# A change to a kernel

A Trainium2 kernel in raw Bass. Each change is traced through the code before it is run; then its result is given, and at the end why.

## The inputs

From the reference program:

~~~python
D_MODEL = 1024
BATCH = 1
SEQ = 256
DEPTH = 1
HEAD_DIM = 64
SWA_HEADS = 8
SWA_KV_HEADS = 2
SWA_WINDOW = 128
SWA_BLOCK = 128
RNN_WIDTH = D_MODEL
RNN_BLOCKS = 16
RNN_BLOCK_WIDTH = RNN_WIDTH // RNN_BLOCKS
RNN_CONV = 4
RGLRU_C = 8.0
MOBA_HEADS = 8
MOBA_BLOCK = 256
MOBA_TOPK = 3
NUM_BUCKETS = 32
MAX_DISTANCE = 2048
D_FF = 2816
FFN_CONV = 3
RMS_EPS = 1e-6
NEG_INF = -1e30
N_BRANCH = 3
SWA_Q = SWA_HEADS * HEAD_DIM
SWA_KV = SWA_KV_HEADS * HEAD_DIM
MOBA_W = MOBA_HEADS * HEAD_DIM
IN_WIDTHS = (SWA_Q, SWA_KV, SWA_KV, RNN_WIDTH, RNN_WIDTH, MOBA_W, MOBA_W, MOBA_W, N_BRANCH * D_MODEL)
IN_OFFSETS = tuple(sum(IN_WIDTHS[:i + 1]) for i in range(len(IN_WIDTHS) - 1))
D_IN = sum(IN_WIDTHS)
D_MIX = SWA_Q + RNN_WIDTH + MOBA_W
DEPTH_2 = 2
MEM_LEN = 256
CONV_D = D_MODEL
CONV_K = 31
N_HEADS = 8
V_DIM = 2 * HEAD_DIM
QK_D = N_HEADS * 2 * HEAD_DIM
ATTN_D = N_HEADS * V_DIM
Q_BLOCK = 128
N_BUCKETS = 32
MAX_DISTANCE_2 = 128
POOL_WINDOWS = (2, 4, 8, 16)
X_HEADS = 4
def setup_inputs(seed=0):
    out = dict(first_inputs(seed))
    for name, value in second_inputs(seed + 1).items():
        if name != "x":
            out[name + "_2"] = value
    return out
def setup_inputs(seed=0):
    import zlib
    import numpy as np
    out = dict(_drawn_inputs(seed))
    spreads = {}
    factors = {'norm_mix': 5.022,
     'norm_ffn': 2.702,
     'qnorm_a': 8.0,
     'knorm_a': 8.0,
     'sinks': 8.0,
     'rnn_conv_b': 7.56,
     'rnn_gate_a_b': 8.0,
     'rnn_gate_x_b': 8.0,
     'qnorm_c': 8.0,
     'knorm_c': 8.0,
     'ffn_conv_b': 6.599,
     'conv_dw_b_2': 2.894,
     'conv_ln_b_2': 6.385,
     'attn_lam_2': 5.036}
    for name, (base, spread) in spreads.items():
        noise = np.random.default_rng([zlib.crc32(name.encode()), seed]).standard_normal(out[name].shape)
        drawn = base * np.exp(spread * noise) if base else spread * noise
        out[name] = __import__('jax').numpy.asarray(drawn.astype(out[name].dtype))
    for name, factor in factors.items():
        out[name] = (out[name] * factor).astype(out[name].dtype)
    return out
~~~

## The kernel

This version passes the check below. Parts that the changes do not touch are left out, as marked.

~~~python
import math
from contextlib import ExitStack
import concourse.bass as bass
from concourse import mybir
F32 = mybir.dt.float32
F32R = mybir.dt.float32r
ALU = mybir.AluOpType
ACT = mybir.ActivationFunctionType
AX_X = mybir.AxisListType.X
P = 128
T = 256
TT = T // P
D = 1024
NF = D // P
# ... lines 15 to 37 left out
def _layout():
    def tile(parts):
        base = sum(n for n, _ in ROW_TILES)
        at = 0
# ... lines 42 to 51 left out
    for l in range(LAYERS):
        tile([(f"norm{l}", 64), (f"dw_b{l}", 8), (f"ln_g{l}", 8), (f"ln_b{l}", 8), (f"pscale{l}", 8),
# ... lines 54 to 60 left out
def plan(stop=None):
    S = []
# ... lines 63 to 71 left out
    def add(kind, **k):
        S.append((kind, k))
    def gemm(w, col, kts, x, evac, ft0=0, form="F", cols=COLS, side=(), src=None, **k):
# ... lines 75 to 78 left out
        for j in range(n):
# ... lines 80 to 82 left out
            u["turn_h"] = turns_of_h.pop(j, None)
# ... lines 84 to 87 left out
            S.extend(row_next)
            row_next.clear()
        S.extend(held)
        held.clear()
        row_next.extend(row_due)
        row_due.clear()
        add(evac, **p)
        return p
    def new_stat():
        stat[0] += 1
        return stat[0]
    def order():
        seen, last, splits, raw = {}, None, [], []
        for kind, k in S:
            if k.get("s") is not None and k["s"] not in seen:
                seen[k["s"]] = last
                last = k["s"]
        for kind, k in S:
            if kind == "unit":
                k["m"] = len(splits)
                splits.append(k)
        for kind, k in S:
            if kind == "mod":
                k["raw"] = len(raw)
                raw.append(k)
            elif kind == "presplit" or (kind == "unit" and k["m"] + AHEAD < len(splits)):
                u = splits[k["m"] if kind == "presplit" else k["m"] + AHEAD]
                u["raw"] = len(raw)
                raw.append(u)
        return S, splits, raw, seen
    def split(buf, gen, src, fts=NF, ft0=0, **k):
        for f in range(fts):
            add("split", buf=buf, gen=gen, src=src, f=f, ft0=ft0, after=readers.get(buf), v=xv[0], **k)
    def spread(main, slots, evac_first=lambda kind, k: False, late=False):
        n = sum(kind == "unit" for kind, _ in main)
        out, seen, put = [], 0, 0
        for i, step in enumerate(main):
            out.append(step)
            seen += step[0] == "unit"
            following = main[i + 1] if i + 1 < len(main) else ("unit", {})
            if step[0] == "unit" and evac_first(*following):
                continue
            if late and following[0] != "unit":
                continue
            while put < len(slots) * seen // n:
                out += slots[put]
                put += 1
        return out
    def collect(fn):
        mark = len(S)
        fn()
        got = S[mark:]
        del S[mark:]
        return got
    def flush_residual():
        for k in pending:
            for p in range(4):
                add("scaled_y", p=p, **k)
                add("residual", p=p, **k)
        pending.clear()
    def x_stats(key):
        flush_residual()
        s = new_stat()
        for p in range(4):
            add("square", key=key, src="x", p=p, v=xv[0])
        add("stat", key=key, s=s)
        add("rstd", key=key, s=s, out="RX")
    def enter(key, name, at_):
        res = pending.pop()
        if res["form"] == "gate_mod":
            add("warm", n=10)
            for p in range(4):
                add("residual", p=p, **res)
                for f in (2 * p, 2 * p + 1):
                    add("split", buf="H", gen=key, src="x", f=f, ft0=0, after=readers.get("H"), v=xv[0], col=(name, at_))
                add("square", key=key, src="x", p=p, v=xv[0])
            s = new_stat()
            held.extend([("stat", dict(key=key, s=s)), ("rstd", dict(key=key, s=s, out="RX"))])
            return
        s = new_stat()
# ... lines 168 to 183 stand in the diff
        for f in range(4):
            add("turn_h", f=f, s=s if f == 3 else None, **k)
        for p in range(4):
            if p == 2:
                add("update_x", p=2, **res)
                add("update_x", p=3, **res)
            for f in (2 * p, 2 * p + 1):
                add("split", f=f, **h)
        turns_of_h[0] = [None, None, dict(k, f=4), dict(k, f=5)]
        turns_of_h[1] = [dict(k, f=6), dict(k, f=7), None, None]
        add("x_rstd_tok", key=key, v=xv[0])
        add("row_wide", key=key)
        row_due.append(("x_row", dict(key=key, s=s)))
    def attention(cfg, n):
        slots, subln = [], []
        if cfg in ("swa", "moba"):
            for i in range(n + 1):
                here, before = dict(cfg=cfg, i=i), dict(cfg=cfg, i=i - 1)
                slots += [([("scores", here)] if i < n else []) + ([("turn", dict(before, m=0))] if i else []),
                          ([("softmax", here)] if i < n else []) + ([("turn", dict(before, m=1))] if i else []),
                          [("pv", before)] if i else []]
            return slots
        for i in range(n + 1):
            here, before = dict(cfg=cfg, i=i), dict(cfg=cfg, i=i - 1)
            if i < n:
                slots.append([("scores", here)])
            if i:
                slots += [[("turn", dict(before, m=m))] for m in range(2 if cfg in ("swa", "moba") else 1)]
                slots[-1] += subln
            slots.append(([("softmax", here)] if i < n else []) + ([("pv", before)] if i else []))
            if i and cfg[:4] == "diff":
                subln = [("subln", dict(before, s=new_stat()))] if i % 2 == 0 else []
                slots.append([] if i < n else subln)
        return slots
    def done(tag):
        return stop == tag
    def residual(key, form, **k):
        xv[0] += 1
        pending.append(dict(key=key, form=form, v=xv[0], **k))
    add("setup")
    def mod_tensor(n, s):
        u = dict(n=len(units), w="w_mod", col=n * P, at=n, s=s, by="tensor", src="mod")
        units.append(u)
        return "mod", u
    def mod_vector(n, s, at_):
        steps_ = []
        for half in range(2):
            u = dict(n=len(units), w="w_mod", col=n * COLS, kt0=UNIT_KT * half, nkt=UNIT_KT, cols=COLS, half=half,
                     turn=turns[0], by="vector", src=None)
            units.append(u)
            steps_.append(("mod", u))
        steps_.append(("mod_col", dict(turn=turns[0], at=at_, s=s)))
        turns[0] += 1
        return steps_
    turns = [0]
    initial = new_stat()
    on_pe = [mod_tensor(n, initial) for n in range(6)]
    first_mods, behind = [], []
    for n in range(3, NF):
        first, second, sums = mod_vector(n, initial, 2 * n)
        first_mods += [first, on_pe.pop(0), second] + behind
        behind = [sums]
    first_mods += on_pe + behind + [("mod_sum", dict(first=0, count=2 * NF, s=initial))]
    S += first_mods[:8]
    add("params", part=0)
    add("turn_x")
    for p in range(4):
        add("square", key="b1x", src="x", p=p, v=0)
    add("x_stat")
    add("log_exp")
    add("x_rstd")
    S += first_mods[8:16]
    add("bias")
    S += first_mods[16:-1]
    for m in range(AHEAD):
        add("presplit", m=m)
    S += first_mods[-1:]
    add("adapt", key="b1h", rstd="b1x", shift=0, scale=1, norm="norm_mix", after=None, v=0)
    def z1(name, j, evac, form="F", cols=COLS, **k):
        gemm("w_in", W_IN_1[name][0] + j * COLS, NF, ("H", "b1h"), evac, form=form, cols=cols, **k)
    waiting, normed = [], []
    def qk_units(name, n, dst, gain):
        for j in range(n):
# ... lines 267 to 272 left out
            if name == "ka":
                gemm("w_in", W_IN_1["ka"][0], NF, ("H", "b1h"), "evac_qk", src="dup", **k)
# ... lines 275 to 294 left out
    def branch(b, gens):
        row, kts, ft0, gate = {"oa": (0, 4, 0, 0), "ob": (512, 8, 0, 1), "oc": (1536, 4, 4, 2)}[gens]
        for c in range(4):
            gemm("w_in", W_IN_1["g"][0] + gate * D + c * COLS, NF, ("H", "b1h"), "evac_gate", scaled=False, ft=2 * c)
# ... lines 299 to 309 left out
    def inputs_swa():
        qk_units("qa", 2, "qa", 0)
        qk_units("ka", 1, "ka", 1)
        gemm("w_in", W_IN_1["va"][0], NF, ("H", "b1h"), "evac_v1", form="T", cols=128, dst="va", c0=0)
# ... lines 314 to 322 left out
    def merge_b():
        split("G", "ob", "XC", half=True)
        branch(1, "ob")
    def mod_slots(chunks):
        slots, behind = [], []
        for n in chunks:
            s = new_stat()
            first, second, sums = mod_vector(n, s, 0)
            slots += [[first], [second] + behind]
            behind = [sums, ("mod_sum", dict(first=2 * n, count=2, s=s))]
        return slots + [behind]
# ... lines 334 to 339 left out
    def oa_part():
        split("G", "oa", "qa", fts=4)
# ... lines 342 to 348 left out
    def merge_c():
        split("G", "oc", "qc", fts=4, ft0=4)
# ... lines 351 to 356 left out
    split("H", "b1m", "MG", mg=("b1", 2), half=True)
    for c in range(4):
        gemm("w_out", c * COLS, NF, ("H", "b1m"), "evac_y", ft=2 * c, sq=None, yk="b1r")
# ... lines 360 to 363 left out
    add("adapt", key="b1g", rstd="b1f", shift=3, scale=4, norm="norm_ffn", after=readers["H"], v=xv[0])
    add("pads_f1")
    for j in range(11):
        gemm("w_up", j * COLS, NF, ("H", "b1g"), "evac_up1", j=j, val=0)
        gemm("w_up", DFF + j * COLS, NF, ("H", "b1g"), "evac_up1", j=j, val=1)
# ... lines 369 to 381 left out
    def ffn(l, i):
        key = f"l{l}f{i}"
        enter(key, f"norm{l}", (0, 6)[i] * 8)
        for j in range(11):
            gemm("w1", j * COLS, NF, ("H", key), "evac_ffn_gate", l=l, i=i, j=j)
            gemm("w3", j * COLS, NF, ("H", key), "evac_ffn_val", l=l, i=i, j=j)
# ... lines 388 to 396 left out
            gemm("w2", c * COLS, 22, ("HID", key), "evac_ytok", form="T", c=c, yk=key, l=l, i=i)
        add("y_rstd", key=key, half=True)
        residual(key, "normed", half=True)
    def z2(l, name, j, evac, form="F", **k):
        gemm("w_in_2", W_IN_2[name] + j * COLS, NF, ("H", f"l{l}m"), evac, form=form, l=l, **k)
    def mixer(l):
        key = f"l{l}m"
        enter(key, f"norm{l}", 16)
        add("pads2", l=l, hid_unit=readers["HID"])
        def glu(js):
            for j in js:
                z2(l, "gt", j, "evac_gate", scaled=True, ft=2 * j)
                z2(l, "a", j, "evac_glu", ft=2 * j)
        def keys_values():
            for j in range(4):
                z2(l, "k", j, "evac_scaled", dst="k", ft=2 * j, by=1.0)
            add("hankel", which=2, l=l, after=("unit", readers["HID"]))
            for j in range(4):
                z2(l, "v", j, "evac_v2", form="T", dst="v", c0=j * COLS)
            z2(l, "q", 0, "evac_scaled", dst="q", ft=0, by=HD ** -0.5)
        def queries_pool():
            after = readers.get("G")
            def inputs(j):
                z2(l, "pool", j, "evac_v2", form="T", cols=2 * COLS, dst="pt", c0=j * COLS)
            def query(j):
                z2(l, "q", j, "evac_scaled", dst="q", ft=2 * j, by=HD ** -0.5)
            def window(g):
                add("window", l=l, g=g, gen=key + "p", after=after, s=new_stat())
            inputs(2)
            query(1)
            window(3)
            inputs(0)
            window(2)
            query(2)
            window(1)
            query(3)
            window(0)
            for g in (3, 2, 1, 0):
                gemm("pool_w", 0, 2, ("G", key + "p"), "evac_pool_w", ft0=2 * g, l=l, g=g)
            merge(0, 8, "pool_o", "q", True)
        def merge(b, gate, w, gen, first):
            for c in range(4):
                z2(l, "gates", gate + c, "evac_gate", scaled=True, ft=2 * c)
                gemm(w, c * COLS, NF, ("G", key + gen), "evac_branch", l=l, ft=2 * c, first_branch=first, mg=(key, b))
        def merge_attention():
            split("G", key + "a", "q")
            merge(1, 4, "attn_o", "a", False)
        def conv(features):
            return [[("conv31", dict(l=l, f=f, part=part))] for f in features for part in range(CONV_PARTS)]
        glu((0,))
        main = collect(lambda: (glu((1, 2, 3)), keys_values()))
        main += spread(collect(queries_pool), attention(f"diff{l}", 8),
                       lambda kind, k: kind == "evac_scaled" and k["dst"] == "q" and k["ft"] == 6)
        last = collect(merge_attention)
        half = 1 + [i for i, (kind, _) in enumerate(last) if kind == "evac_branch"][0]
        S.extend(spread(main + last[:half], conv(range(0, NF, 2))))
        add("gain", key=key, l=l, row=3, tile="m", after=("turned", f"diff{l}", 7, 0))
        norm = [[("cln_mean", dict(l=l, s=new_stat()))], [("cln_var", dict(l=l, s=new_stat()))]]
        norm += [[("cln_out", dict(l=l, p=p))] for p in range(4)]
        S.extend(spread(last[half:], norm))
        split("G", key + "c", "TMP", half=True)
        merge(2, 0, "conv_pw", "c", False)
        add("log_exp")
        split("H", key + "o", "MG", mg=(key, 2), half=True)
        mem = f"l{l}cm"
        add("mem_load", l=l, after=("split", "H", key + "o", 7))
        for c in range(4):
            start = len(S)
            gemm("w_out_2", c * COLS, NF, ("H", key + "o"), "evac_ytok", form="T", c=c, yk=key, l=l)
            if c in (1, 2):
                first = next(i for i in range(start, len(S)) if S[i][0] == "unit")
                S.insert(first + 1 if c == 2 else len(S), ("mem_turn", dict(l=l, half=c - 1)))
            if c == 2:
                split("M", mem, "memf", col=(f"memn{l}", 0))
                for p in range(4):
                    add("square", key=mem, src="memf", p=p, v=0)
        add("y_rstd", key=key, half=False)
        s = new_stat()
        add("stat", key=mem, s=s)
        add("rstd", key=mem, s=s, out="RM")
# ... lines 477 to 488 stand in the diff
            gemm("xattn_kv", D + j * COLS, NF, ("M", mem), "evac_v2", form="T", l=l, dst="xv", c0=j * COLS)
        def queries(j):
            gemm("xattn_q", j * COLS, NF, ("H", key), "evac_scaled", l=l, dst="xq", ft=2 * j, by=(D // 4) ** -0.5)
        add("gain", key=key, l=l, row=5, tile="c", after=("unit", readers["M"]))
        queries(0)
        heads = attention(f"cross{l}", 4)
        main = collect(lambda: [(values(i), queries(i + 1)) for i in range(3)])
        S.extend(spread(main, heads[:7]))
        S.extend(heads[7] + heads[8] + heads[9] + heads[10])
        values(3)
        for steps_ in heads[11:]:
            S.extend(steps_)
        split("H", key + "o", "xq")
        for c in range(4):
            gemm("xattn_o", c * COLS, NF, ("H", key + "o"), "evac_ytok", form="T", c=c, yk=key, l=l)
        add("y_rstd", key=key, half=False)
        residual(key, "normed", half=False)
    for l in range(LAYERS):
        ffn(l, 0)
        if done(f"f{l}0"):
            break
        mixer(l)
        if done(f"m{l}"):
            break
        cross(l)
        if done(f"c{l}"):
            break
        ffn(l, 1)
        if done(f"f{l}1"):
            break
    res = pending.pop()
    for p in range(4):
        add("update_x", p=p, **res)
    return order()
def build(nc, a, out, scratch, marks, final, stop=None):
    steps, splits, raws, stat_before = plan(stop)
    ctx = ExitStack()
    sb = lambda name, shape, dt=F32: ctx.enter_context(nc.sbuf_tensor(name, shape, dt))
    RAWB = sb("raw_weights", [P, RAW, UNIT_KT, COLS])
    sb("spacing", [P, 16])
    WH, WL = sb("weights_hi", [P, SPLIT, UNIT_KT, COLS], F32R), sb("weights_lo", [P, SPLIT, UNIT_KT, COLS], F32R)
    X, Y = sb("x_res", [P, NF, T]), sb("y", [P, NF, T])
    SQ = sb("squares", [P, NF, T])
    RX, RY, RQ = sb("rstd_x", [P, T]), sb("rstd_y", [P, T]), sb("rstd_q", [P, 2, T])
    RT = sb("rstd_tok", [P, TT])
    ASQ = sb("small_squares", [P, 2, 2, T])
    CT = sb("param_cols", [P, NCOLS])
    HALFB = sb("half_gate_bias", [P, 2 * NF])
    MODC = sb("mod_cols", [P, 48])
    ACC = sb("mod_partial", [P, 2, COLS])
    CC, SP4, QG = sb("silu_c", [P, NF]), sb("softplus4", [P, NF]), sb("qk_gains", [P, 4])
    ONES, IDENT, FLIP, HEADS = (sb(n, [P, P]) for n in ("ones", "ident", "flip", "headsum"))
    EPS = sb("eps", [P, 4])
    LAM, SINK = sb("neg_lam", [P, LAYERS]), sb("neg_sinks", [P, 8])
    SX, SY, SS = sb("x_sums", [P, TT]), sb("y_sums", [P, TT, 4]), sb("y_sum", [P, TT])
    RYT = sb("rstd_y_tok", [P, TT])
    NM, DEN, RD, ES = sb("neg_max", [P, 4]), sb("den", [P, 4]), sb("rden", [P, 4]), sb("sink_exp", [P, 4])
    HH, HL = sb("h_hi", [P, NF, T], F32R), sb("h_lo", [P, NF, T], F32R)
    def overlay(**shapes):
        with ExitStack() as c:
            return {n: c.enter_context(nc.sbuf_tensor(n, *(s if isinstance(s, tuple) else (s,)), F32)
                                       if not isinstance(s, tuple) else nc.sbuf_tensor(n, s[0], s[1]))
                    for n, s in shapes.items()}
    R = F32R
    o_set = overlay(rows=[P, len(ROW_TILES), P], xtok=[P, TT, D], onehot=[33, 3, LINE], relb=[33, 24],
                    lines=[8, 3, LINE], lamb=[P, LAYERS * 4 * HD], lamp=[P, LAYERS * 2, HD], lams=[P, LAYERS * 2],
                    spt=[P, 6, NF], sgc=[P, NF], sinks_in=[P, 8], c_cols=[P, NF])
    o_b1 = overlay(gh=([P, NF, T], R), gl=([P, NF, T], R), qa=[P, 4, T], ka=[P, 2, T], va=[P, TT, 128],
                   qc=[P, 4, T], kc=[P, 4, T], vc=[P, TT, 512], hank1=[P, 8, T], e1=[P, 2, 2, 2, T], pt1=[P, 768],
                   xr=[P, NF, RNN_K - 1 + T], xc=[P, NF, T], s_all=[P, NF, T], rg=[P, 2, 2, T],
                   gt1=[P, 2, 2, T], bd=[P, NF, 2, P])
    o_f1 = overlay(hidh=([P, 22, T], R), hidl=([P, 22, T], R), up=[P, 2, 2, T + FFN_K - 1], uc=[P, 2, 2, 2, T],
                   fe1=[P, 2, T], hf1=[P, 2, 2, T])
    o_f2 = overlay(hidh2=([P, 22, T], R), hidl2=([P, 22, T], R), fa=[P, 2, 2, T], fe=[P, 2, 2, T], fb=[P, 2, T],
                   hf=[P, 2, 2, T], gain_f=[P, D])
    o_m = overlay(gh2=([P, NF, T], R), gl2=([P, NF, T], R), q=[P, NF, T], k=[P, NF, T], v=[P, TT, D],
                  hank2=[P, 8, T], e2=[P, 2, 2, T], pt2=[P, 384], zp=[P, NF, CONV_K - 1 + T],
                  pu=[P, NF, T], tmp2=[P, NF, T], gt2=[P, 2, 2, T], bt2=[P, 2, T],
                  win=[P, 4, T + P])
    o_c = overlay(mh=([P, NF, T], R), ml=([P, NF, T], R), xq=[P, NF, T], xk=[P, NF, T], xv=[P, TT, D],
# ... lines 569 to 580 left out
    PB = ctx.enter_context(nc.psum_tensor("misc_ps", [P, 4, 512], F32))
# ... lines 582 to 586 left out
    names = [f"raw_landed{i}" for i in range(RAW)] + [
# ... lines 588 to 590 left out
        "vec_split", "act_conv", "vec_conv", "hidden_rest", "vec_mod", "c_in", "rows_in2", "act_gelu", "vec_gelu", "pe_mod", "act_setup", "vec_setup",
        "pe_setup", "pool_setup"]
    sems = {n: ctx.enter_context(nc.semaphore(n)) for n in names}
# ... lines 594 to 601 left out
    def at(*reached):
        assert reached in marks or not final, reached
        return marks.get(reached, (None, 1))[1]
# ... lines 605 to 608 left out
    XBUF = {"H": (HH, HL), "M": (o_c["mh"], o_c["ml"])}
# ... lines 610 to 654 left out
    def source(k):
        if k["src"] == "MG":
            return MGS["b1" if k["mg"][0] == "b1" else "m"][:, k["f"], :]
        if k["src"] == "turned":
            return PB[:, k["f"] % 4, 0:T]
        return BUF[k["src"]][:, k["f"], :]
    def ready_of(k):
        src, f, gen = k["src"], k["f"], k["gen"]
        return {"x": ("x", k["v"], f // 2), "turned": ("h_turned", gen, f), "qa": ("o", "swa", f), "qc": ("o", "moba", f), "XC": ("ob", f),
# ... lines 664 to 681 left out
    def _(sp):
# ... lines 683 to 689 left out
        for l in range(LAYERS):
            src |= {f"norm{l}": a["norm_g_2"][l], f"dw_b{l}": a["conv_dw_b_2"][l], f"ln_g{l}": a["conv_ln_g_2"][l],
# ... lines 692 to 703 left out
                    ap = src[name]
                    first = used.get(name, 0)
                    used[name] = first + n
                    flat = bass.AP(tensor=ap.tensor, offset=ap.offset + first * P, ap=[[P, n], [1, P]])
                    sp.dma_start(o_set["rows"][at_:at_ + n, i, :], flat).then_inc(sems[sem], 16)
                    up(sem, mark, by=16)
        for u in raws:
            r = u["raw"]
            if r == RAW:
                sp.dma_start(IDENT[:], a["ident"]).then_inc(sems["ident_in"], 16)
                up("ident_in", ("ident",), by=16)
                load_rows((0,), "rows_in", ("rows",))
                sp.dma_start(o_set["xtok"][:], a["x"][0].rearrange("(t p) d -> p t d", p=P)).then_inc(sems["x_in"], 16)
                up("x_in", ("xtok",), by=16)
                sp.dma_start(FLIP[:], a["flip"]).then_inc(sems["consts_in"], 16)
                up("consts_in", by=16)
                sp.dma_start(HEADS[:], a["headsum"]).then_inc(sems["consts_in"], 16)
                up("consts_in", ("consts",), by=16)
            if r == 2 * NF + 3:
                load_rows(range(1, len(ROW_TILES)), "rows_in2", ("rows2",))
            if r >= RAW:
                sp.wait_ge(*done(("free", r - RAW)))
            w = W_DRAM[u["w"]](u).rearrange("(k p) n -> p k n", p=P)
            if u["src"] == "mod":
                sp.dma_start(mod_raw(r), w[:, :, u["col"]:u["col"] + P]).then_inc(sems[f"raw_landed{r % RAW}"], 16)
                up(f"raw_landed{r % RAW}", ("landed", r), by=16)
                continue
            w = w[:, u["kt0"]:u["kt0"] + u["nkt"], :]
            dst = RAWB[:, r % RAW, 0:u["nkt"], :] if u["src"] == "dup" else unit_of(RAWB, r % RAW, u)
            sem = f"raw_landed{r % RAW}"
            if u["src"] == "dup":
                for g in range(4):
                    c = u["col"] + (g // 2) * HD
                    sp.dma_start(dst[:, :, g * HD:(g + 1) * HD], w[:, :, c:c + HD]).then_inc(sems[sem], 16)
                    up(sem, ("landed", r), by=16)
            else:
                sp.dma_start(dst, w[:, :, u["col"]:u["col"] + u["cols"]]).then_inc(sems[sem], 16)
                up(sem, ("landed", r), by=16)
        for p in range(4):
            s = slice(p * COLS, (p + 1) * COLS)
            sp.wait_ge(sems["vec_norm"], at("x", last_x, p))
            sp.dma_start(out[0].rearrange("(t p) d -> p t d", p=P)[:, :, s], XT[:, :, s]).then_inc(sems["y_out"], 16)
            up("y_out", by=16)
        sp.wait_ge(sems["y_out"], count["y_out"])
    @block.tensor
    def _(pe):
        state = dict(att=None, scores=None)
        def stat_free(s):
            if stat_before.get(s) is not None:
                pe.wait_ge(*done(("stat_read", stat_before[s])))
        def pe_turned(k):
            f = k["f"]
            pe.wait_ge(sems["vec_norm"], at("x", k["v"], f // 2))
            if f >= 4:
                pe.wait_ge(sems["vec_split"], at("split", "H", k["key"], f - 4))
            for t in range(TT):
                mm = pe.transpose(PB[:, f % 4, t * P:(t + 1) * P], XT[:, t, f * P:(f + 1) * P], IDENT[:])
            mm.then_inc(sems["pe_norm"], 1)
            up("pe_norm", ("h_turned", k["key"], f))
        def pe_warm(k):
            if state["att"] is not None:
                pe.wait_ge(sems["vec_attn"], at("o_raw", *state["att"]))
                if state["att"][0][:4] == "diff":
                    pe.wait_ge(sems["act_attn"], at("o_sq", *state["att"]))
            for i in range(k["n"]):
                pe.matmul(TURN[:, 0:P], ONES[:], IDENT[:], start=True, stop=True)
        def pe_turn_h(k):
            if state["att"] is not None:
                pe.wait_ge(sems["vec_attn"], at("o_raw", *state["att"]))
            if k["f"] == 3:
                stat_free(k["s"])
            pe_turned(k)
        def pe_x_tok(k):
            pe.wait_ge(sems["vec_norm"], at("x", k["v"], 3))
            if k["t"]:
                pe.wait_ge(sems["act_norm"], at("x_tok", k["t"] - 1))
            for f in range(NF):
                mm = pe.transpose(PBF[:, f * P:(f + 1) * P], X[:, f, k["t"] * P:(k["t"] + 1) * P], IDENT[:])
            mm.then_inc(sems["pe_norm"], 1)
            up("pe_norm", ("x_tok_ps", k["t"]))
        def pe_x_row(k):
            stat_free(k["s"])
            pe.wait_ge(sems["vec_norm"], at("row_wide", k["key"]))
            for t in range(TT):
                mm = pe.matmul(STAT[:, t * P:(t + 1) * P], ROWS[:, t, :], IDENT[:], start=True, stop=True)
            mm.then_inc(sems["pe_norm"], 1)
            up("pe_norm", ("stat", k["s"]))
        def pe_unit(u):
            xh, xl = xbuf(*u["x"])
            m = u["m"] % SPLIT
            pe.wait_ge(sems["weights_rest"], at("rest", u["m"]))
            if u["first"]:
                if u["pair"] >= 2:
                    pe.wait_ge(*done(("evac", u["pair"] - 2)))
                else:
                    pe.wait_ge(sems["vec_setup"], at("x", 0, 3))
            ps = GP[:, u["pair"] % 2, :, :]
            tiles = u["cols"] // P if u["form"] == "F" else TT
            if u["last"] and u.get("c") == 3:
                for c in range(TT):
                    for kt in range(u["nkt"]):
                        f = u["ft0"] + u["kt0"] + kt
                        pe.wait_ge(*done(("split", *u["x"], f)))
                        for n, (w, x) in enumerate(((WH, xh), (WH, xl), (WL, xh))):
                            mm = pe.matmul(ps[:, c, 0:u["cols"]], x[:, f, c * P:(c + 1) * P], unit_of(w, m, u)[:, kt, :],
                                           start=False, stop=kt == u["nkt"] - 1 and n == 2)
                    mm.then_inc(sems["gemm_done"], 1)
                    up("gemm_done", ("tile", u["pair"], c))
                mark(("unit", u["n"]), "gemm_done")
                return
            for kt in range(u["nkt"]):
                if u["turn_h"] is not None and u["turn_h"][kt] is not None:
                    pe_turned(u["turn_h"][kt])
                for c in range(tiles):
                    f = u["ft0"] + u["kt0"] + kt
                    if c == 0:
                        pe.wait_ge(*done(("split", *u["x"], f)))
                    for n, (w, x) in enumerate(((WH, xh), (WH, xl), (WL, xh))):
                        start = u["first"] and kt == 0 and n == 0
                        stop_ = u["last"] and kt == u["nkt"] - 1 and n == 2
                        if u["form"] == "F":
                            mm = pe.matmul(ps[:, c, 0:T], w[:, m, kt, c * P:(c + 1) * P], x[:, f, :],
                                           start=start, stop=stop_)
                        else:
                            mm = pe.matmul(ps[:, c, 0:u["cols"]], x[:, f, c * P:(c + 1) * P],
                                           unit_of(w, m, u)[:, kt, :], start=start, stop=stop_)
            mm.then_inc(sems["gemm_done"], 1)
            up("gemm_done", ("unit", u["n"]))
        def pe_window(k):
            ps, u, g = STAT.rearrange("p (a t) -> p a t", a=2), BUF["pt"], k["g"]
            stat_free(k["s"])
            pe.wait_ge(*done(("tm", "pt", k["l"], g * COLS)))
            pe.wait_ge(sems["windows_in"], at("win", k["l"]))
            for i in range(2):
                f = 2 * g + i
                pe.matmul(ps[:, i, 0:T], u[:, 0, f * P:(f + 1) * P], o_m["win"][:, g, 0:T], start=True, stop=False)
                mm = pe.matmul(ps[:, i, P:T], u[:, 1, f * P:(f + 1) * P], o_m["win"][:, g, T:T + P], start=False, stop=True)
            mm.then_inc(sems["pe_norm"], 1)
            up("pe_norm", ("stat", k["s"]))
        def pe_params(k):
            if k["part"] == 0:
                pe.wait_ge(sems["ident_in"], at("ident"))
                pe.wait_ge(sems["rows_in"], at("rows"))
            else:
                pe.wait_ge(sems["rows_in2"], at("rows2"))
                pe.wait_ge(sems["act_setup"], at("lines_read"))
            for i in ((0,) if k["part"] == 0 else range(1, len(ROW_TILES))):
                n = ROW_TILES[i][0]
                t = pe.transpose(PBF[:, i * P:i * P + n], o_set["rows"][0:n, i, :], IDENT[0:n, 0:n])
            t.then_inc(sems["pe_setup"], 1)
            up("pe_setup", ("rows_T", k["part"]))
        def pe_turn_x(k):
            pe.wait_ge(sems["x_in"], at("xtok"))
            for f in range(NF):
                for t in range(TT):
                    mm = pe.transpose(GPF[:, f * T + t * P:f * T + (t + 1) * P], o_set["xtok"][:, t, f * P:(f + 1) * P],
                                      IDENT[:])
            mm.then_inc(sems["pe_setup"], 1)
            up("pe_setup", ("x_T",))
        def pe_mod(u):
            if u["by"] == "vector":
                return
            pe.wait_ge(*done(("landed", u["raw"])))
            pe.wait_ge(sems["vec_setup"], at("cc"))
            stat_free(u["s"])
            for kt in range(NF):
# ... lines 870 to 934 left out
                pe.wait_ge(sems["vec_norm"], at("qk", "qa" if k["cfg"] == "swa" else "qc", k["i"] // 2 * 2))
                pe.wait_ge(sems["vec_norm"], at("qk", "ka", 0))
# ... lines 937 to 954 left out
        def pe_turn(k):
# ... lines 956 to 968 left out
            up("pe_attn", ("turned", k["cfg"], k["i"], m))
# ... lines 970 to 1029 left out
                pe.wait_ge(sems["vec_norm"], at("memf", f"l{k['l']}", 0))
# ... lines 1031 to 1037 left out
        parts = dict(unit=pe_unit, warm=pe_warm, window=pe_window, params=pe_params, turn_x=pe_turn_x, mod=pe_mod, mod_col=pe_mod_col, bias=pe_bias, stat=pe_stat, x_stat=pe_x_stat, turn_h=pe_turn_h, x_tok=pe_x_tok, x_row=pe_x_row,
# ... lines 1039 to 1045 left out
    def _(act):
# ... lines 1047 to 1053 left out
                act.wait_ge(sems["gemm_done"], at("unit", splits[m - SPLIT]["n"]))
# ... lines 1055 to 1109 left out
        def act_adapt(k):
            for f in range(NF):
                act.wait_ge(sems["vec_norm"], at("adapted", k["key"], f))
                if k["after"] is not None:
                    act.wait_ge(sems["gemm_done"], at("unit", k["after"]))
                act.activation(HH[:, f, :], Y[:, f, :], ACT.Identity, bias=MODC[:, 8 * k["shift"] + f:8 * k["shift"] + f + 1]).then_inc(sems["act_split"], 1)
                up("act_split", ("split_hi", "H", k["key"], f))
# ... lines 1117 to 1121 left out
                act.wait_ge(sems["gemm_done"], at("unit", k["after"]))
# ... lines 1123 to 1128 left out
            act.wait_ge(sems["gemm_done"], at("unit", k["last_unit"]))
# ... lines 1130 to 1136 left out
                act.wait_ge(sems["gemm_done"], at("unit", k["last_unit"]))
            if c == 0 and state["y_sum"] is not None:
                act.wait_ge(sems["vec_norm"], at("y_sum", state["y_sum"]))
# ... lines 1140 to 1142 left out
                    act.wait_ge(sems["gemm_done"], at("tile", k["id"], t))
# ... lines 1144 to 1147 left out
            act.wait_ge(sems["vec_norm"], at("y_sum", k["key"]))
# ... lines 1149 to 1157 left out
            act.wait_ge(sems["vec_norm"], at("x", k["v"], 3))
# ... lines 1159 to 1172 left out
            act.wait_ge(sems["gemm_done"], at("unit", k["last_unit"]))
# ... lines 1174 to 1186 left out
            act.wait_ge(sems["gemm_done"], at("unit", k["last_unit"]))
# ... lines 1188 to 1202 left out
        def act_turn(k):
            c, m = att(k["cfg"], k["i"]), k["m"]
            act.wait_ge(sems["pe_attn"], at("turned", k["cfg"], k["i"], m))
# ... lines 1206 to 1220 left out
            act.wait_ge(sems["gemm_done"], at("unit", k["last_unit"]))
# ... lines 1222 to 1226 left out
            act.wait_ge(sems["gemm_done"], at("unit", k["last_unit"]))
# ... lines 1228 to 1267 left out
            act.wait_ge(sems["gemm_done"], at("unit", k["last_unit"]))
# ... lines 1269 to 1290 left out
            act.wait_ge(sems["gemm_done"], at("unit", k["last_unit"]))
# ... lines 1292 to 1336 left out
                act.wait_ge(sems["gemm_done"], at("unit", k["after"]))
# ... lines 1338 to 1341 left out
            act.wait_ge(sems["gemm_done"], at("unit", k["last_unit"]))
# ... lines 1343 to 1346 left out
        parts = dict(setup=act_setup, params=act_params, bias=act_bias, log_exp=act_log_exp, square=act_square, x_rstd=act_x_rstd, rstd=act_rstd, adapt=act_adapt,
                     split=act_split, evac_y=act_evac_y, evac_ytok=act_ytok, y_rstd=act_y_rstd, x_tok=act_x_tok, x_rstd_tok=act_x_rstd_tok, x_row=act_x_row, evac_qk=act_evac_qk, qk_norm=act_qk_norm,
# ... lines 1349 to 1367 left out
    def _(dve):
        state = dict(late=None)
        gain_of = {k["key"]: GAIN[k["tile"]] for kind, k in steps if kind == "gain"}
# ... lines 1371 to 1476 left out
        def vec_adapt(k):
# ... lines 1478 to 1480 left out
            dve.wait_ge(sems["vec_norm"], up("vec_norm"))
            dve.tensor_tensor(a8, a8, col(k["norm"], 0, 8), ALU.mult).then_inc(sems["vec_norm"], 1)
            dve.wait_ge(sems["vec_norm"], up("vec_norm"))
            dve.wait_ge(sems["act_norm"], at("rstd", k["rstd"]))
            dve.wait_ge(sems["line_out"], at("lines_out"))
            for f in range(NF):
                dve.scalar_tensor_tensor(out=Y[:, f, :], in0=X[:, f, :], scalar=a8[:, f:f + 1], in1=RX[:], op0=ALU.mult, op1=ALU.mult).then_inc(sems["vec_norm"], 1)
                up("vec_norm", ("adapted", k["key"], f))
                for g in ((f - 1,) if f < NF - 1 else (f - 1, f)):
                    if g < 0:
                        continue
                    dve.wait_ge(sems["act_split"], at("split_hi", "H", k["key"], g))
                    c = 8 * k["shift"] + g
                    dve.scalar_tensor_tensor(out=HL[:, g, :], in0=Y[:, g, :], scalar=MODC[:, c:c + 1], in1=HH[:, g, :], op0=ALU.add, op1=ALU.subtract).then_inc(sems["vec_norm"], 1)
                    up("vec_norm", ("split", "H", k["key"], g))
        def vec_split(k):
# ... lines 1497 to 1500 left out
            dve.wait_ge(sems["act_split"], at("split_hi", k["buf"], k["gen"], d))
# ... lines 1502 to 1506 left out
            ins.then_inc(sems["vec_split"], 1)
            up("vec_split", ("split", k["buf"], k["gen"], d))
# ... lines 1509 to 1514 left out
                                         op0=ALU.mult, op1=ALU.add).then_inc(sems["vec_norm"], 1)
# ... lines 1516 to 1523 left out
                    dve.tensor_reduce(SS[:], SY[:], AX_X, ALU.add).then_inc(sems["vec_norm"], 1)
# ... lines 1525 to 1535 left out
                                         op0=ALU.mult, op1=ALU.add).then_inc(sems["vec_norm"], 1)
# ... lines 1537 to 1539 left out
            dve.tensor_copy(ROWS, RT[:].unsqueeze(2).to_broadcast([P, TT, P])).then_inc(sems["vec_norm"], 1)
# ... lines 1541 to 1543 left out
            dve.tensor_copy(RT[:], STAT.rearrange("p (t q) -> p t q", q=P)[:, 0:TT, 0]).then_inc(sems["vec_norm"], 1)
            dve.wait_ge(sems["vec_norm"], up("vec_norm", ("stat_read", k["s"])))
# ... lines 1546 to 1558 left out
            dve.wait_ge(sems["gemm_done"], at("unit", k["last_unit"]))
# ... lines 1560 to 1563 left out
        def vec_v2(k):
            dve.wait_ge(sems["gemm_done"], at("unit", k["last_unit"]))
            if k["x"][0] == "H":
# ... lines 1567 to 1643 left out
        def vec_pads1(k):
            dve.wait_ge(sems["vec_norm"], at("split", "H", "b1h", 7))
# ... lines 1646 to 1708 left out
                dve.wait_ge(sems["gemm_done"], at("unit", k["last_unit"]))
# ... lines 1710 to 1717 left out
            dve.wait_ge(sems["gemm_done"], at("unit", k["last_unit"]))
# ... lines 1719 to 1729 left out
            dve.wait_ge(sems["gemm_done"], at("unit", k["last_unit"]))
# ... lines 1731 to 1733 left out
        def vec_ffn_val(k):
            b, V, key = k["j"] % 2, "vec_ffn", k["x"][1]
            fa, fe, fb = o_f2["fa"][:, b], o_f2["fe"][:, b], o_f2["fb"]
            dve.wait_ge(sems["gemm_done"], at("unit", k["last_unit"]))
# ... lines 1738 to 1743 left out
            if k["j"] >= 2:
                dve.wait_ge(sems["hidden_rest"], at("split", "HID", key, 2 * (k["j"] - 2)))
            dve.tensor_tensor(o_f2["hf"][:, b], fa, fb[:], ALU.mult).then_inc(sems["vec_ffn"], 1)
            up("vec_ffn", ("hidden", key, k["j"]))
        def vec_up1(k):
# ... lines 1749 to 1761 left out
            if v == 1:
# ... lines 1763 to 1766 left out
                if j >= 2:
                    dve.wait_ge(sems["hidden_rest"], at("split", "HID", "b1u", 2 * (j - 2)))
# ... lines 1769 to 1773 left out
            dve.wait_ge(sems["gemm_done"], at("unit", k["hid_unit"]))
# ... lines 1775 to 1778 left out
            dve.wait_ge(sems["gemm_done"], at("unit", k["last_unit"]))
# ... lines 1780 to 1798 left out
        def vec_window(k):
            f = 2 * k["g"]
            dve.wait_ge(sems["act_split"], at("split_hi", "G", k["gen"], f))
            dve.tensor_tensor(o_m["gl2"][:, f:f + 2, :], STAT.rearrange("p (a t) -> p a t", a=2), o_m["gh2"][:, f:f + 2, :], ALU.subtract).then_inc(sems["vec_split"], 1)
            up("vec_split", ("split", "G", k["gen"], f))
            mark(("split", "G", k["gen"], f + 1), "vec_split")
            mark(("stat_read", k["s"]), "vec_split")
        def vec_pool_w(k):
            l, g = k["l"], k["g"]
            dve.wait_ge(sems["gemm_done"], at("unit", k["last_unit"]))
            for i in range(2):
                f = 2 * g + i
                dve.wait_ge(sems["act_split"], at("split_hi", "G", f"l{l}mq", f))
                dve.scalar_tensor_tensor(out=o_m["gl2"][:, f, :], in0=slot(k["id"])[:, i, :], scalar=col(f"pscale{l}", f), in1=o_m["gh2"][:, f, :], op0=ALU.mult, op1=ALU.subtract).then_inc(sems["vec_split"], 1)
                up("vec_split", ("split", "G", f"l{l}mq", f))
            mark(("evac", k["id"]), "vec_split")
# ... lines 1815 to 1838 left out
                            PBF[:, 0:1024]).then_inc(sems["vec_norm"], 1)
            up("vec_norm", ("memf", f"l{k['l']}", half))
        parts = dict(setup=vec_setup, params=vec_params, turn_x=vec_turn_x, mod=vec_mod, mod_sum=vec_mod_sum, adapt=vec_adapt, split=vec_split,
# ... lines 1842 to 1862 left out
    def _(pool):
# ... lines 1864 to 1900 left out
        def pool_hid_split(k):
# ... lines 1902 to 1906 left out
            up("hidden_rest", ("split", "HID", k["gen"], 2 * k["j"]))
            mark(("split", "HID", k["gen"], 2 * k["j"] + 1), "hidden_rest")
# ... lines 1909 to 1913 left out
        def pool_mem_load(k):
            pool.wait_ge(sems["vec_split"], at(*k["after"]))
# ... lines 1916 to 1923 left out
def shape_constants():
# ... lines 1925 to 1941 left out
    for w in (2, 4, 8, 16):
        behind = t[None, :] - t[:, None]
        share = (1.0 / np.minimum(t + 1, w)).astype(np.float32)
        m = np.where((behind >= 0) & (behind < w), share[None, :], np.float32(0.0)) - np.eye(T, dtype=np.float32)
# ... lines 1946 to 1965 left out
~~~

## The check

Each version is built for the chip and then run in the instruction-level simulator with its race detector on. The run must end, and the outputs must be finite and agree with the reference within bounds. A version can fail by a data race, a semaphore race, a deadlock, NaN or inf, wrong values, a read of memory that it has not written, or a refusal by the build. The simulator fills memory that was never written with NaN and refuses most reads of bytes that still belong to an earlier tile.

## Change 1, to the kernel above

~~~diff
--- before.py
+++ after.py
@@ -168,16 +168,23 @@
         k = dict(key=key, v=xv[0])
         h = dict(buf="H", gen=key, src="turned", ft0=0, after=readers.get("H"), v=xv[0], col=(name, at_))
         if key[2] == "c":
-            def turned():
+            def updated():
                 for p in range(4):
                     add("update_x", p=p, **res)
-                for f in range(NF):
+                for f in range(4):
                     add("turn_h", f=f, s=s if f == 3 else None, **k)
+            def turned():
+                for f in range(4):
                     add("split", f=f, **h)
+                for f in range(4, NF):
+                    add("turn_h", f=f, s=s if f == 3 else None, **k)
                 add("x_rstd_tok", key=key, v=xv[0])
                 add("row_wide", key=key)
+            def rooted():
+                for f in range(4, NF):
+                    add("split", f=f, **h)
                 add("x_row", key=key, s=s)
-            return turned
+            return updated, turned, rooted
         add("warm", n=10)
         add("update_x", p=0, **res)
         add("update_x", p=1, **res)
@@ -477,12 +484,12 @@
         residual(key, "normed", half=False)
     def cross(l):
         key, mem = f"l{l}c", f"l{l}cm"
-        turned = enter(key, f"norm{l}", 32)
+        behind = enter(key, f"norm{l}", 32)
         for j in range(4):
             gemm("xattn_kv", j * COLS, NF, ("M", mem), "evac_scaled", l=l, dst="xk", ft=2 * j, by=1.0)
-            if j == 0:
+            if j < 3:
                 evac = S.pop()
-                turned()
+                behind[j]()
                 S.append(evac)
         add("rstd_cols", key=mem, s=new_stat())
         def values(j):
~~~

### Trace

1. The diff, hunk by hunk.
   - Hunk 1, in `enter` for keys with `key[2] == "c"`: the single closure `turned` becomes three.
     - `updated` adds `update_x` p 0..3 and `turn_h` f 0..3.
     - `turned` adds `split` f 0..3, `turn_h` f 4..7, `x_rstd_tok` and `row_wide`.
     - `rooted` adds `split` f 4..7 and `x_row`.
     - Touched, among others: X, XT, PB banks 0..3 (`misc_ps`), HH and HL, RT, ROWS, STAT, and semaphores `vec_norm`, `pe_norm`, `act_split` and `vec_split`.
   - Hunk 2, in `cross`: the closures run after the units of j = 0, 1 and 2 of the `xattn_kv` key loop, each before that j's evacuation. Before, everything ran at j = 0.

2. Order of steps, old against new.
   - Old: units j0; `update_x` 0..3; (`turn_h` f, `split` f) for f 0..7; `x_rstd_tok`; `row_wide`; `x_row`; evac j0; units j1.
   - New: units j0; `update_x` 0..3; `turn_h` 0..3; evac j0; units j1; `split` 0..3; `turn_h` 4..7; `x_rstd_tok`; `row_wide`; evac j1; units j2; `split` 4..7; `x_row`; evac j2; units j3; evac j3; `rstd_cols`.
   - `S.pop()` must take the evacuation. The end of `gemm` reads `add(evac, **p)` after the `row_next` and `held` extensions, so the last entry is the evacuation for every j. This closes.

3. Plan values. Does late calling change `after`, `v` or `s`?
   - `h` and `k` are built inside `enter`, before any `xattn_kv` unit, so `readers.get("H")` and `xv[0]` are frozen there.
   - `s = new_stat()` also runs there. `turn_h` f = 3 carries `s=s`, and f 4..7 carry None in both versions.
   - `order()` first meets `s` at `turn_h` 3, after the `mem` statistic and before that of `rstd_cols`, as in the old order. This closes.

4. Deadlock over the turns.
   - `pe_turned` for f >= 4 holds `pe.wait_ge(sems["vec_split"], at("split", "H", k["key"], f - 4))`. f = 4 needs split 0 and f = 7 needs split 3.
   - Splits 0..3 need `h_turned` 0..3, which the tensor queue issues after units j0 and before units j1.
   - ScalarE and VectorE meet splits 0..3 after evac j0, which needs units j0 and nothing that comes later. Units j1 need `("M", mem)` splits made earlier.
   - Splits 4..7 come after evac j1 and need turns 4..7, issued before units j2.
   - No wait in the printed lines points back. The inner bodies of `act_x_rstd_tok` and the weight splits are left out, but their order among themselves is forward. No cycle is seen.

5. PB banks at turns 0..3.
   - f 0..3 write `PB[:, f % 4, ...]`, banks 0, 1, 2 and 3. `pe_turn_h` has `if k["f"] == 3: stat_free(k["s"])`, which frees the statistic before bank 3 is overwritten.
   - That guard on f = 3 alone fits only a STAT in bank 3. `STAT.rearrange("p (a t) -> p a t", a=2)` is used with 256-column halves, so STAT is 512 fp32 wide, exactly one 2 KiB bank. The line that names STAT is left out, but these two lines fix it well.
   - Banks 0 and 1 were last read by the `memf` copies, and `xattn_kv` units wait on M splits that follow them. The placement after units j0 is kept, so this closes.

6. Bank 3 at turn 7.
   - f = 7 writes `PB[:, 3, 0:256]` after waiting for `vec_split` of f = 3. `vec_split` waits `act_split` of the same feature, so both readers of turn 3 are finished. This closes.
   - The data of turn 7 must then stay until split 7 reads it. `source(k)` for `"turned"` returns `PB[:, k["f"] % 4, 0:T]`, so ScalarE and VectorE read columns 0..255 of bank 3.

7. What does `pe_x_row` wait on before it writes bank 3?
   - Its lines are `stat_free(k["s"])`, then `pe.wait_ge(sems["vec_norm"], at("row_wide", k["key"]))`, then `pe.matmul(STAT[:, t * P:(t + 1) * P], ROWS[:, t, :], IDENT[:], start=True, stop=True)` for t = 0, 1. It writes STAT columns 0..255, the same bytes as turn 7.
   - `stat_free` waits for the reader of the statistic before `s`, which is the `mem` one, long finished. It says nothing about split 7.
   - In the old order VectorE ran splits 0..7 and then `row_wide`. The skill page on PSUM gives VectorE's queue as strict FIFO, and `vec_split` of 7 waits for ScalarE's high part, so the `row_wide` increment stood behind both readers of bank 3. That wait was the hidden guard.
   - In the new order `row_wide` is in `turned`, ahead of evac j1 and of splits 4..7. Its increment can arrive while none of splits 4..7 has started.

8. Does another tensor wait between turn 7 and `x_row` restore the order?
   - Tensor queue: turn 4..7, units j2, `x_row`. Units j2 wait on `weights_rest`, on `("evac", pair - 2)`, that is evac j0, and on `("split", *u["x"], f)` with x = `("M", mem)`.
   - Evac j0 precedes splits 0..3. M splits are older still. The weights of units j2 were requested AHEAD units earlier, so their preparation stands before splits 4..7 in the plan.
   - None of these waits names `("split", "H", key, 7)`, and none comes after it on its engine. The first use of H in the attention is `queries(0)`, later than `x_row`.
   - The trailing reader is ordered only on its own side. ScalarE and VectorE wait for `h_turned` 7 and then read, with no edge from split 7 to `x_row`.

9. The ffn path, as a comparison.
   - It adds splits 0..7, then `x_rstd_tok` and `row_wide`, and queues `x_row` as due. There too `row_wide` follows split 7 on VectorE, so the guard is present. Only the cross path loses it.

10. How would it show?
    - The tensor engine writes bank 3, all 128 partitions, while ScalarE or VectorE may read the same columns. If the write lands first, feature 7 of H takes statistic numbers; if it overlaps, the Trainium skill's PSUM page describes a bank collision between two engines on one bank and quadrant.
    - Units j2 take some time, so splits 4..7 may well finish first in the simulated timing, but nothing orders the pair, and a race detector judges the order.

11. Remaining places.
    - HH and HL writes by splits 4..7: `after` names the last reader of H, issued earlier. Turns read XT after `("x", v, f // 2)`. `rstd_cols` comes after `x_row` and frees STAT through `stat_read` of `s`. No other fault is found.

12. Ranking. The one fault is bank 3, where the tensor write of `x_row` is no longer ordered after the ScalarE and VectorE reads of split 7. Wrong values or NaN would only follow from it on some timings; the missing order holds on every schedule. The forecast is a data race on PSUM in the first cross layer. The remaining doubt is the hidden definition of STAT.

Verdict before the run: it fails with a data race (chance of passing: 8 in 100).

### Result

The version failed with a data race.

~~~text
PsumBankConflict: PSUM bank conflict (core 0): PE WRITE(misc_ps) and the earlier Activation READ(misc_ps) both use PSUM bank 7, partitions 0-31, and nothing orders them: the earlier instruction is Activation instruction #862 and engine PE is only synchronized with Activation instructions through #856.
Prior Instruction I-25433 : ACT Activation wait:S[gemm_done]>=330 out=[dt.float32r@h_hi_set+1792:[[2048, 128], [1, 256]]] in=[dt.float32@misc_ps_set+1536:[[2048, 128], [1, 256]], 0, dt.float32@param_cols_set+347:[[1014, 128], [1, 1]], 0] func=ActivationFunctionType.Copy  update:S[act_split]++1
Current Instruction I-12100 :  PE Matmult wait:S[vec_norm]>=81 out=[dt.float32@misc_ps_set+1536:[[2048, 128], [1, 128]]] in=[dt.float32@ident_set:[[128, 128], [1, 128]], dt.float32@small_squares_set:[[1024, 128], [1, 128]]] start_tensor_calc=True stop_tensor_calc=True tile_size=(128, 128) tile_position=(0, 0) 
~~~

## Trying a fix

Steps 7 and 8 found this. Offset 1536 of `misc_ps` is bank 3, the message's bank 7; `h_hi` offset 1792 is feature 7. `pe_x_row` waits only for `vec_norm` 81, so Activation #862 lies beyond #856. It needs a wait for split 7.

~~~diff
--- before.py
+++ after.py
@@ -791,4 +791,5 @@
         def pe_x_row(k):
             stat_free(k["s"])
+            pe.wait_ge(sems["vec_split"], at("split", "H", k["key"], 7))
             pe.wait_ge(sems["vec_norm"], at("row_wide", k["key"]))
             for t in range(TT):
~~~

VectorE raises `vec_split` for split 7 after it has waited for ScalarE's high part, so the new wait covers both readers of bank 3. Splits 4..7 precede `x_row` in the plan and need only turns 4..7 and evac j1, all issued earlier, so no cycle arises. On the ffn path the wait restates an existing order. The remaining risk is a second race in left-out bodies, such as the users of `small_squares` after `row_wide`. Chance of passing: 88 in 100.

The patched version passed the check.

The run confirms that the added wait orders `x_row` after both readers of bank 3; the patched version was not run on a chip. It cures the fault and gives up only a start of `x_row` before split 7 is done. Moving `row_wide` into `rooted`, behind splits 4..7, should also serve by the same in-order argument, but would move more of the change; it was not run. "Waits only for `vec_norm` 81" is false: `stat_free(k["s"])` waits too. So is "need only": `h` carries `after=readers.get("H")`.

## Why change 1 failed

The rule, from the Trainium skill's PSUM page, is that two engines on one bank and quadrant must be ordered by a semaphore. Before change 1, `row_wide` followed all eight splits on VectorE. That in-order queue, with the `act_split` wait in `vec_split`, held the `row_wide` increment behind both readers.

A run on a chip can go wrong: two engines on one bank and quadrant at once raise `PSUM_COLLISION` and colliding readers mostly get wrong data, and an earlier write would replace feature 7. How often the accesses meet on a chip was not measured.

The trace in hindsight. The forecast was right. Steps 7 and 8 decided it, and they hold: `row_wide` stands ahead of splits 4..7, and neither `stat_free` nor any wait of units j2 speaks of split 7.

Step 5 inferred STAT's bank from printed uses because its definition is left out; offset 1536 in the message settles that it starts at bank 3 of `misc_ps`. Step 8 argued about weight preparation from left-out lines; the message does not show where that preparation stands, but it settles that no wait of PE reached ScalarE's read for split 7, since PE is synchronized only through #856. Step 11's remark that `rstd_cols` frees STAT also rests on a body left out. No second fault was named, and the patched version passed.

To carry over. When steps are moved apart on an in-order engine, list every wait on a later step of that engine that also covered the earlier ones, and check that each reader of a reused PSUM bank still has a semaphore path to the next writer.
